# A change to a kernel

A Trainium2 kernel in raw Bass. Each change is traced through the code before it is run; then its result is given, and at the end why.

## The inputs

From the reference program:

~~~python
D_MODEL = 1024
BATCH = 1
SEQ = 1024
DEPTH = 1
DEC_BATCH = 8
DEC_SEQ = 8
PAST_LEN = 8192
PAGE_SIZE = 128
EPS = 1e-6
CONV_W = 4
LRU_WIDTH = D_MODEL
LRU_BLOCKS = 16
LRU_BLOCK = LRU_WIDTH // LRU_BLOCKS
LRU_C = 8.0
GLA_HEADS = 4
GLA_DK = D_MODEL // (2 * GLA_HEADS)
GLA_DV = D_MODEL // GLA_HEADS
GLA_RANK = 16
GLA_TAU = 16.0
GLA_CHUNK = 64
SSD_HEADS = 16
SSD_HEADDIM = D_MODEL // SSD_HEADS
SSD_WIDTH = SSD_HEADS * SSD_HEADDIM
SSD_GROUPS = 2
SSD_STATE = 64
SSD_CHUNK = 64
SSD_CONV_CH = SSD_WIDTH + 2 * SSD_GROUPS * SSD_STATE
MEM_TOKENS = 256
XA_HEADS = 4
XA_HD = D_MODEL // XA_HEADS
D_FF = 256 * (-(-(8 * D_MODEL) // (3 * 256)))
N_BRANCH = 3
IN_SIZES = (LRU_WIDTH, LRU_WIDTH,
            GLA_HEADS * GLA_DK, GLA_HEADS * GLA_DK, GLA_HEADS * GLA_DV, GLA_HEADS * GLA_DV, GLA_RANK,
            SSD_WIDTH, SSD_CONV_CH, SSD_HEADS,
            N_BRANCH * D_MODEL)
N_IN = sum(IN_SIZES)
kernel_name = 'hybrid_lru_gla_ssd_decoder_step'
~~~

The reference program's inputs, by name, type and shape:

~~~text
x_prompt: float32 [1, 1024, 1024]
x_sample: float32 [8, 8, 1024]
mem_prompt: float32 [1, 256, 1024]
state_lru_h: float32 [1, 8, 1024]
state_lru_conv: float32 [1, 8, 3, 1024]
state_gla_S: float32 [1, 8, 4, 128, 256]
state_ssd_h: float32 [1, 8, 16, 64, 64]
state_ssd_conv: float32 [1, 8, 3, 1280]
cache_mem_k: float32 [1, 8, 256, 4, 256]
cache_mem_v: float32 [1, 8, 256, 4, 256]
norm_mix: float32 [1, 1024]
w_in: float32 [1, 1024, 10528]
lru_conv_w: float32 [1, 4, 1024]
lru_conv_b: float32 [1, 1024]
lru_wa: float32 [1, 16, 64, 64]
lru_ba: float32 [1, 1024]
lru_wx: float32 [1, 16, 64, 64]
lru_bx: float32 [1, 1024]
lru_lambda: float32 [1, 1024]
w_lru_out: float32 [1, 1024, 1024]
gla_w_alpha: float32 [1, 16, 512]
gla_b_alpha: float32 [1, 512]
gla_norm: float32 [1, 256]
w_gla_out: float32 [1, 1024, 1024]
ssd_conv_w: float32 [1, 4, 1280]
ssd_conv_b: float32 [1, 1280]
ssd_dt_bias: float32 [1, 16]
ssd_a_log: float32 [1, 16]
ssd_d: float32 [1, 16]
ssd_norm: float32 [1, 1024]
w_ssd_out: float32 [1, 1024, 1024]
w_mix_out: float32 [1, 1024, 1024]
norm_xattn: float32 [1, 1024]
norm_mem: float32 [1, 1024]
w_xq: float32 [1, 1024, 1024]
w_xk: float32 [1, 1024, 1024]
w_xv: float32 [1, 1024, 1024]
w_xo: float32 [1, 1024, 1024]
norm_ffn: float32 [1, 1024]
w_ffn_gate: float32 [1, 1024, 2816]
w_ffn_up: float32 [1, 1024, 2816]
w_ffn_down: float32 [1, 2816, 1024]
norm_final: float32 [1024]
~~~

## The kernel

This version passes the check below. Parts that the changes do not touch are left out, as marked.

~~~python
from contextlib import ExitStack
import concourse.bass as bass
from concourse import mybir
F32 = mybir.dt.float32
F32R = mybir.dt.float32r
ALU = mybir.AluOpType
ACT = mybir.ActivationFunctionType
AX_X = mybir.AxisListType.X
P = 128
D = 1024
DT = D // P
LP = 1024
# ... lines 13 to 15 left out
T = LP + TS
TT = LP // P
GROUPS = [(0, 384), (384, 384), (768, 320)]
# ... lines 19 to 24 left out
CT = SCC // P
# ... lines 26 to 31 stand in the diff
WT = 1152
SLOTS = 3
GELU_C = 0.7978845608028654
C_LX, C_LG, C_Q, C_K, C_V, C_R, C_LOW = 0, 1024, 2048, 2560, 3072, 4096, 5120
C_Z, C_XBC, C_DT, C_GATE = 5136, 6160, 7440, 7456
R_CONV, R_H0, R_CW, R_CB, R_BA, R_BX, R_LAM = 0, 24, 32, 36, 37, 38, 39
R_NMIX, R_NX, R_NFFN, R_NFIN, R_NMEM, R_NSSD, R_GLA, NROW = 40, 41, 42, 43, 44, 45, 46, 47
Q_CONV, Q_CW, Q_CB, QROW = 0, 24, 28, 29
def gap_parts(b, tiles, gaps):
    parts, steps = {}, 3 * DT
    todo = [(t, g) for t in tiles for g in range(len(GROUPS))]
    at = 0
    for gap, n in gaps:
        parts[gap] = []
        while n:
            m = min(n, steps - at)
            parts[gap].append((f"og{b}_{todo[0][0]}", *todo[0], at, at + m))
            at, n = at + m, n - m
            if at == steps:
                at = 0
# ... lines 52 to 71 left out
GAPS |= gap_parts(2, range(DT), [(("q", _q, _i), 12) for _q in range(2 * TT) for _i in range(2)]
# ... lines 73 to 78 stand in the diff
                jobs.append(f"{name}:{g}")
            if first == 0 and g == 0:
                w.append(("in", C_GATE + int(name[2]) * D + t * P, f"{name}:2"))
    def banks(name, n=len(GROUPS)):
        jobs.extend(f"{name}:{g}" for g in range(n))
    def use(tiles, *names, n=len(GROUPS)):
        for name in names:
            banks(name, n)
        if len(tiles) == 2 and len(w) % SLOTS == SLOTS - 1:
            tiles = tiles[::-1]
        w.extend((*tile, f"{names[-1]}:{n - 1}") for tile in tiles)
    for c in range(TT + 1):
        if c == 2:
            jobs.extend(["pk0", "pk1"])
        banks(f"xt{c}", 2)
    def out_jobs(b, name):
        for t in range(DT):
# ... lines 96 to 104 stand in the diff
    for t in range(DT):
        if t + 1 < DT:
            use([("in", C_LX + (t + 1) * P)], f"lx{t + 1}")
# ... lines 108 to 160 left out
    banks(f"sy{q + 1}", 1)
    for i in range(2):
        gap(("s", NB + i))
# ... lines 164 to 183 stand in the diff
        if c < PAIRS:
            banks(f"sk{2 * c}", 4)
# ... lines 186 to 207 left out
WLIST, JOBS = plan()
# ... lines 209 to 218 left out
FIRST_W = {}
for _n, _tile in enumerate(WLIST):
    FIRST_W.setdefault(_tile[:2], _n)
def build(nc, ins, outs):
    I, O = ins, outs
    ctx = ExitStack()
    with ctx:
        def sb(name, shape, dt=F32):
            return ctx.enter_context(nc.sbuf_tensor(name, shape, dt))
        def sem(name):
            return ctx.enter_context(nc.semaphore(name))
# ... lines 230 to 233 left out
        def at(name, shape, dt, offset):
            return nc.alloc_sbuf_tensor_at(name, shape, dt, offset=base + offset)
        HALF = 4 * DT * T
        Hh = at("Hh", [P, DT, T], F32R, 0)
        Hl = at("Hl", [P, DT, T], F32R, HALF)
        Yh = at("Yh", [P, DT, T], F32R, 2 * HALF)
# ... lines 240 to 249 stand in the diff
        Wh = at("Wh", [P, SLOTS, DT, P], F32R, 4 * HALF + 4 * SLOTS * DT * P)
        Wr = at("Wr", [P, SLOTS, DT, P], F32, 4 * HALF)
        Wl = at("Wl", [P, SLOTS, DT, P], F32R, 4 * HALF)
        WK = sb("WK", [P, 8 * WT])
        ident = sb("ident", [P, P])
        ones = sb("ones", [P, P])
# ... lines 256 to 264 left out
        PV = sb("PV", [P, DT, NROW])
# ... lines 266 to 271 left out
        NSC = sb("NSC", [P, DT])
        LAM = sb("LAM", [P, 4, DT])
        EPSC = sb("EPSC", [P, 1])
        ST = sb("ST", [P, 48])
        def wk(i, n=WT, off=0):
            return WK[:, i * WT + off:i * WT + off + n]
        PS = ctx.enter_context(nc.psum_tensor("PS", [P, RING, 512], F32))
        PM = ctx.enter_context(nc.psum_tensor("PM", [P, 2, 512], F32))
# ... lines 280 to 314 left out
        def XW(q):
            c, g = divmod(q, 2)
# ... lines 317 to 327 stand in the diff
        Ps = at("Ps", [P, 2 * M], F32, 4 * HALF + 8 * DT * M)
        PTs = at("PTs", [P, 4, P], F32, 4 * HALF + 8 * DT * M + 8 * M)
        Os = at("Os", [P, 2 * XD], F32, 4 * HALF + 8 * DT * M + 16 * M)
# ... lines 331 to 345 left out
            return LP + LS * b - first_token(b)
# ... lines 347 to 354 stand in the diff
            return wk(1)[:, 0:T] if t % 2 == 0 else YA[:, min(t + 2, DT - 1)]
# ... lines 356 to 369 left out
        w_loaded = [sem(f"w_loaded{i}") for i in range(SLOTS)]
        w_split = sem("w_split")
        w_hi = sem("w_hi")
# ... lines 373 to 377 left out
        stored = sem("stored")
# ... lines 379 to 382 left out
        def ready(eng, name):
            i, n = JOB[name]
            eng.wait_ge(ps_ready[i], n + 1)
        def read(eng, name):
            i, n = JOB[name]
            eng.wait_ge(ps_free[i], n + 1)
        def free_bank(eng, name):
            i, n = JOB[name]
            if n:
                eng.wait_ge(ps_free[i], n)
# ... lines 393 to 411 left out
        def bank(name):
            return PS[:, JOB[name][0]]
        def done(ins, name):
            ins.then_inc(ps_ready[JOB[name][0]], 1)
# ... lines 416 to 422 stand in the diff
                sems[name] = sem(name)
            return sems[name]
# ... lines 425 to 432 left out
        def _(sp):
# ... lines 434 to 471 left out
            for n, (kind, col, _) in enumerate(WLIST):
# ... lines 473 to 479 left out
                if kind == "fd":
# ... lines 481 to 483 left out
                    sp.dma_start(dst, tile.rearrange("(k p) m -> p k m", p=P)).then_inc(w_loaded[n % SLOTS], 16)
                elif kind == "lowdt":
                    for i, start in enumerate((C_LOW, C_DT)):
                        tile = I["w_in"][0, :, start:start + 64]
                        ins = sp.dma_start(Wr[:, n % SLOTS, :, 64 * i:64 * i + 64], tile.rearrange("(k p) m -> p k m", p=P))
                        ins.then_inc(w_loaded[n % SLOTS] if i else S("dt_in"), 16)
                else:
                    tile = I[src[kind]][0, :, col:col + P]
                    sp.dma_start(Wr[:, n % SLOTS], tile.rearrange("(k p) m -> p k m", p=P)).then_inc(w_loaded[n % SLOTS], 16)
        @block.gpsimd
        def _(pool):
            chain = [0]
            def link(ins):
                chain[0] += 1
                ins.then_inc(masks, 1)
                pool.wait_ge(masks, chain[0])
# ... lines 500 to 527 left out
            def split_to(end):
                for n in range(splits[0], min(end, NW)):
# ... lines 530 to 537 stand in the diff
                splits[0] = max(splits[0], end)
            split_to(FIRST_W["in", C_Z + 7 * P] + 1 + SLOTS)
            def weight_x(q, part=None):
# ... lines 541 to 554 left out
                elif part != "skip":
                    dst = pairs(wk(5)[0:TS, g * 512:(g + 1) * 512])
                    pool.tensor_tensor(dst, x, per_head(WJ(c)), ALU.mult).then_inc(S("wx2"), 1)
# ... lines 558 to 580 left out
        def _(pe):
# ... lines 582 to 591 left out
            def fill(gap):
                for name, t, g, first, end in GAPS[gap]:
                    w = FIRST_W["in", C_GATE + int(name[2]) * D + t * P]
                    t0, n = GROUPS[g]
                    if first == 0:
                        pe.wait_ge(w_split, w + 1)
                        free_bank(pe, f"{name}:{g}")
                    for s in range(first, end):
                        L, R = ((Wh, Hh), (Wh, Hl), (Wl, Hh))[s % 3]
# ... lines 601 to 604 left out
            def project(name, w, Rh, Rl):
                pe.wait_ge(w_split, w + 1)
                for g in range(len(GROUPS)):
                    project_group(name, w, g, Rh, Rl)
            def project_by_tile(names, w, by_tile, between={}):
                pe.wait_ge(w_split, w + 2)
                for name in names:
                    for g in range(len(GROUPS)):
                        free_bank(pe, f"{name}:{g}")
                for k in range(DT):
                    if k in between:
                        between[k]()
                    pe.wait_ge(S(by_tile[0]), by_tile[1] + k + 1)
                    for j, name in enumerate(names):
                        for i, (L, R) in enumerate(((Wh, Hh), (Wh, Hl), (Wl, Hh))):
                            for g, (t0, n) in enumerate(GROUPS):
                                mm = pe.matmul(bank(f"{name}:{g}")[:, 0:n], L[:, (w + j) % SLOTS, k, :],
                                               R[:, k, t0:t0 + n], start=(k == 0 and i == 0),
# ... lines 623 to 628 stand in the diff
                for c in range(TT + 1):
# ... lines 630 to 655 left out
            def out_jobs(b, kind):
                for t in range(DT):
                    if b == 0:
                        project(f"og{b}_{t}", FIRST_W["in", C_GATE + b * D + t * P], Hh, Hl)
# ... lines 660 to 668 stand in the diff
                for k in range(DT):
                    if k % 4 == 0:
                        free_bank(pe, f"{name}:{k // 4}")
                    mm = turn(bank(f"{name}:{k // 4}")[:, k % 4 * P:(k % 4 + 1) * P], MR[:, i, k * P:(k + 1) * P], P)
                    if k % 4 == 3:
                        done(mm, f"{name}:{k // 4}")
# ... lines 675 to 695 left out
            pe.wait_ge(w_split, 2)
# ... lines 697 to 985 left out
# ... lines 986 to 1006 stand in the diff
                    free_bank(pe, f"{name}:{m}")
                    for t in range(4):
                        mm = turn(bank(f"{name}:{m}")[:, t * P:(t + 1) * P], src[:, t, m * P:(m + 1) * P], P)
                    done(mm, f"{name}:{m}")
            for t in range(DT):
                name, w = f"mx{t}", FIRST_W["mix", t * P]
                pe.wait_ge(w_split, w + 1)
                if t == 0:
                    for g in range(3):
                        free_bank(pe, f"mx0:{g}")
                    for k in range(DT):
                        pe.wait_ge(S("mi_lo"), k + 1)
# ... lines 1019 to 1022 left out
                for g in range(3):
# ... lines 1024 to 1027 left out
                    for c in range(3 * g, 3 * g + 3):
                        n = P if c < TT else TS
# ... lines 1030 to 1053 stand in the diff
                    read(pe, f"xq{DT - 1}:2")
# ... lines 1055 to 1154 left out
            for a in range(2):
                read(pe, f"xv{TT - 1}:{a}")
# ... lines 1157 to 1175 stand in the diff
                if c:
                    e = c - 1
                    pe.wait_ge(S("f_lo"), 2 * c)
                    for t in range(DT):
                        name = f"fd{e}_{t}"
                        w = FIRST_W["fd", (e, t // 4)]
                        pe.wait_ge(w_split, w + 1)
                        for g, (t0, n) in enumerate(GROUPS):
                            free_bank(pe, f"{name}:{g}")
                            for k in range(2):
                                for i, (L, R) in enumerate(((Wh, Fh), (Wh, Fl), (Wl, Fh))):
                                    lhsT = L[:, w % SLOTS].rearrange("p (k a) m -> p k (a m)", k=2)[:, k, t % 4 * P:(t % 4 + 1) * P]
                                    mm = pe.matmul(bank(f"{name}:{g}")[:, 0:n], lhsT, R[:, e % 2, k, t0:t0 + n],
                                                   start=(k == 0 and i == 0), stop=(k == 1 and i == 2))
                            done(mm, f"{name}:{g}")
# ... lines 1191 to 1197 stand in the diff
                name = f"yt{c}"
# ... lines 1199 to 1207 left out
        def _(act):
            chain = [0]
            def link(ins):
                chain[0] += 1
                ins.then_inc(act_chain, 1)
                act.wait_ge(act_chain, chain[0])
# ... lines 1214 to 1222 left out
            def store(dst, src):
                n_stores[0] += 1
                act.dma_start(dst, src).then_inc(stored, 16)
# ... lines 1226 to 1237 left out
            def copy_gates(gap):
                for name, t, g, first, end in GAPS[gap]:
# ... lines 1240 to 1246 left out
                    if g == 2:
# ... lines 1248 to 1253 stand in the diff
                    act.dma_start(merged[b, t], wk(4 + t % 2)[:, 0:T]).then_inc(S(f"m_put{t % 2}"), 16)
# ... lines 1255 to 1258 left out
                    act.dma_start(wk(2 + t % 2)[:, 0:T], merged[b - 1, t]).then_inc(S(f"m_get{t % 2}"), 16)
# ... lines 1260 to 1265 stand in the diff
                        link(act.activation(KVh[:, DT - 1, 0:D], MR[:, i], ACT.Square, accum_out=ST[:, 30 + i:31 + i]))
                    act.activation(ST[:, 30:32], ST[:, 30:32], ACT.Sqrt, bias=EPSC[:], scale=1.0 / D)\
                        .then_inc(S("act_step"), 1)
                if b > 0:
                    branch_done(act, b)
                    if b == 2:
                        act.dma_start(MR, I["mem_prompt"][0].rearrange("(m p) f -> p m f", p=P)).then_inc(S("mem_in"), 16)
                    get_gate(0)
                    get_gate(1)
                    for t in range(DT):
                        act.wait_ge(S(f"m_get{t % 2}"), 32 * ((b - 1) * DT // 2 + t // 2 + 1))
# ... lines 1277 to 1288 stand in the diff
                    else:
                        branch_done(act, b)
                    all_groups(f"og{b}_{t}", wk(t % 2), ACT.Tanh, scale=0.5)
                    if t:
                        put(t - 1)
# ... lines 1294 to 1299 stand in the diff
                if c == 0:
# ... lines 1301 to 1308 left out
            def roots_x(c):
# ... lines 1310 to 1314 left out
                act.activation(ST[0:n, c:c + 1], ST[0:n, c:c + 1], ACT.Sqrt, bias=EPSC[0:n],
                               scale=1.0 / D).then_inc(S("x_std"), 1)
# ... lines 1317 to 1325 left out
            act.activation(LAM[:, 0], LAM[:, 0], ACT.Exp, scale=-1.0).then_inc(S("act_step"), 1)
# ... lines 1327 to 1346 left out
            for t in range(DT):
                act.activation(wk(6)[:, 0:T], GB(t), ACT.Square).then_inc(S("g_sq"), 1)
# ... lines 1349 to 1354 left out
                act.activation(wk(2)[:, 0:T], wk(2)[:, 0:T], ACT.Exp, bias=NSC[:, t:t + 1],
                               scale=NSC[:, t:t + 1]).then_inc(S("a"), 1)
                all_groups(f"li{t}", wk(4), ACT.Tanh, bias=SC[:, t, 2:3], scale=0.5)
                act.wait_ge(S("g_inner"), t + 1)
                act.activation(wk(6)[:, 0:T], wk(6)[:, 0:T], ACT.Tanh, scale=GELU_C).then_inc(S("g_tanh"), 1)
                act.wait_ge(S("u_var"), t + 1)
                act.activation(wk(3)[:, 0:T], wk(3)[:, 0:T], ACT.Sqrt, scale=0.25).then_inc(S("u_mult"), 1)
# ... lines 1362 to 1670 left out
            act.wait_ge(stored, 16 * n_stores[0])
# ... lines 1672 to 1686 left out
            act.activation(YI[1][0:TS], PM[0:TS, 1, :], ACT.Copy).then_inc(S("act_step"), 1)
# ... lines 1688 to 1700 left out
            def load_xt(t):
                cols = slice(t * P, (t + 1) * P)
                act.dma_start(XT[:, t % 2, 0:TT], I["x_prompt"][0, :, cols].rearrange("(c p) f -> p c f", p=P))\
# ... lines 1704 to 1778 stand in the diff
            def probs(c):
# ... lines 1780 to 1784 left out
                for h in range(XH):
                    ins = act.activation(Pr(c)[0:n, h * M:(h + 1) * M],
                                         bank(f"{name}:{h // 2}")[0:n, h % 2 * M:(h % 2 + 1) * M], ACT.Exp, bias=ST[0:n, 32 + 4 * (c % 2) + h:33 + 4 * (c % 2) + h],
                                         scale=XD ** -0.5,
# ... lines 1789 to 1863 left out
            for k in range(DT):
# ... lines 1865 to 1874 stand in the diff
                    name = f"fg{c}_{i}"
# ... lines 1876 to 1879 left out
                    act.activation(wk(q % 4)[:, 0:T], wk(4 + q % 2)[:, 0:T], ACT.Tanh, scale=0.5).then_inc(S("f_th"), 1)
                    act.wait_ge(S("f_h"), q + 1)
# ... lines 1882 to 1884 left out
            for t in range(DT):
# ... lines 1886 to 1892 stand in the diff
            act.wait_ge(S("nrm_rs"), 1)
            for c in range(TT + 1):
# ... lines 1895 to 1898 left out
                for a in range(2):
                    ready(act, f"{name}:{a}")
                    freed(act.activation(wk(c % 2)[0:n, 512 * a:512 * a + 512], bank(f"{name}:{a}")[0:n], ACT.Copy,
                                         scale=ST[0:n, c:c + 1]), f"{name}:{a}")
# ... lines 1903 to 1908 left out
            act.wait_ge(stored, 16 * n_stores[0])
        @block.vector
        def _(dve):
            chain = [0]
            def link(ins):
                chain[0] += 1
                ins.then_inc(dve_chain, 1)
                dve.wait_ge(dve_chain, chain[0])
            def stt(out, in0, scalar, in1, op0, op1):
                return dve.scalar_tensor_tensor(out=out, in0=in0, scalar=scalar, in1=in1, op0=op0, op1=op1)
            MUL, ADD, SUB = ALU.mult, ALU.add, ALU.subtract
            def lo_sum(t):
                dve.wait_ge(S("mi_hi"), t + 1)
                dve.tensor_tensor(Hl[:, t], wk(4 + t % 2)[:, 0:T], Hh[:, t].bitcast(F32), SUB).then_inc(S("mi_lo"), 1)
            def scale_memory():
                dve.wait_ge(S("act_step"), STEP["mem_std"])
                link(dve.reciprocal(ST[:, 30:32], ST[:, 30:32]))
                for i in range(2):
                    dve.tensor_scalar(MR[:, i], MR[:, i], ST[:, 30 + i:31 + i], None, MUL).then_inc(S("mem_scaled"), 1)
            def weigh_memory():
                ready(dve, "mt1:1")
                for i in range(2):
                    name = f"mt{i}"
                    for a in range(2):
                        ready(dve, f"{name}:{a}")
                        ins = dve.tensor_tensor(MRT[:, i, 4 * a:4 * a + 4],
                                                bank(f"{name}:{a}").rearrange("p (k m) -> p k m", k=4),
# ... lines 1936 to 1941 stand in the diff
# ... lines 1942 to 1954 left out
                    else:
                        dve.wait_ge(S(f"m_get{t % 2}"), 32 * ((b - 1) * DT // 2 + t // 2 + 1))
# ... lines 1957 to 1967 stand in the diff
                                 (seqs(dst), lambda k: xin_s[:, :, k:k + LS])):
                    link(dve.tensor_scalar(out, src(0), taps[0], bias, MUL, ADD))
# ... lines 1970 to 1974 left out
            dve.memset(EPSC[:], EPS).then_inc(S("dve_step"), 1)
# ... lines 1976 to 2035 left out
            for t in range(DT):
# ... lines 2037 to 2044 left out
                stt(TZ, U, 1.0, TZ, ADD, MUL).then_inc(S("u_var"), 1)
# ... lines 2046 to 2359 left out
            scale_y(q + 1)
# ... lines 2361 to 2385 stand in the diff
            for k in range(1, DT):
# ... lines 2387 to 2400 stand in the diff
                if c >= 2:
                    read(dve, f"xs{c - 2}:1")
                mx = ST[0:n, 32 + 4 * (c % 2):36 + 4 * (c % 2)]
# ... lines 2404 to 2407 left out
                dve.tensor_scalar(mx, mx, -(XD ** -0.5), None, MUL).then_inc(S("x_max"), 1)
            def probs(c):
# ... lines 2410 to 2415 left out
                dve.tensor_tensor(p, p, bc(sums, M), MUL).then_inc(S("x_p"), 1)
# ... lines 2417 to 2432 left out
            def sample_maxima(j):
# ... lines 2434 to 2436 left out
                dve.tensor_scalar(mx, mx, -(XD ** -0.5), None, MUL).then_inc(S("sp_max"), 1)
            def sample_probs(j):
# ... lines 2439 to 2442 left out
                dve.tensor_tensor(p, p, bc(sums, M), MUL).then_inc(S("sp_p"), 1)
# ... lines 2444 to 2488 left out
            for k in range(DT):
# ... lines 2490 to 2498 stand in the diff
            for c in range(FC + 1):
                for i in range(2 if c < FC else 0):
                    q = 2 * c + i
                    h = wk(q % 4)[:, 0:T]
                    z = wk(4 + q % 2)[:, 0:T]
# ... lines 2504 to 2510 stand in the diff
                        name = f"fu{c}_{i}:{g}"
                        ready(dve, name)
# ... lines 2513 to 2519 stand in the diff
                    for t in range(DT):
                        add_to_x(f"fd{c - 1}_{t}", t)
                        if c == FC and t:
                            gain(t - 1)
                            if t >= 2:
# ... lines 2525 to 2531 stand in the diff
         ("p_gla_S", (1, 1, GH, DK, DV)), ("p_ssd_h", (1, 1, SH, HD, NS)), ("p_ssd_conv", (1, 1, HIST, SCC)),
         ("p_mem_k", (1, 1, M, XH, XD)), ("p_mem_v", (1, 1, M, XH, XD)), ("s_lru_h", (1, NB, D)),
# ... lines 2534 to 2541 left out
def kernel(**inputs):
# ... lines 2543 to 2549 left out
    outs = {name: nc.dram_tensor(f"out_{name}", shape, F32, kind="ExternalOutput").ap() for name, shape in _OUTS}
# ... lines 2551 to 2553 left out
~~~

## The check

Each version is built for the chip and then run in the instruction-level simulator with its race detector on. The run must end, and the outputs must be finite and agree with the reference within bounds. A version can fail by a data race, a semaphore race, a deadlock, NaN or inf, wrong values, a read of memory that it has not written, or a refusal by the build. The simulator fills memory that was never written with NaN and refuses most reads of bytes that still belong to an earlier tile. The race detector takes semaphore waits and drains, with what follows from them, as order. Queue order serves between TensorE's matmuls and transposes, except in the row-tile case below; on another engine it does not order a compute instruction's write after an earlier compute instruction's read, whatever the distance. It also counts as data races, when nothing orders them, two engines on one PSUM bank and 32-partition quadrant, reads included; two matmuls from different row tiles of one tiling mode into one bank and quadrant; and two Pool instructions in which different Q7 cores both read or both write the same 16 partitions, the cores being counted from each operand's start partition. A wait on an engine's compute instruction covers its earlier compute instructions. Most reads of SBUF or PSUM bytes last written under another tensor's name are refused, padding included.

## Change 1, to the kernel above

~~~diff
--- before.py
+++ after.py
@@ -26,6 +26,9 @@
 M = 256
 XH, XD = 4, 256
 PAIRS = NB // 2
+MEM_JOBS = [(kind, t) for kind in ("mk", "mv") for t in range(DT)]
+MEM_BEHIND = [f"ob2_{t}" for t in range(2, DT - 1)] + [f"mx{t}" for t in range(DT)] + [f"xq{t}" for t in range(1, 4)]
+MEM_JOB = dict(zip(MEM_BEHIND, MEM_JOBS))
 FF = 2816
 FT = FF // P
 FC = FT // 2
@@ -73,6 +76,10 @@
                   + [(("s", _b), 12) for _b in range(NB)] + [(("s", NB), 48), (("s", NB + 1), 48)])
 def plan():
     w, jobs = [], []
+    def memory(behind):
+        if behind in MEM_JOB:
+            kind, t = MEM_JOB[behind]
+            use([("x" + kind[1], t * P)], f"{kind}{t}", n=1)
     def gap(key):
         for name, t, g, first, end in GAPS[key]:
             if first == 0:
@@ -96,9 +103,11 @@
             if b == 0:
                 use([("in", C_GATE + b * D + t * P)], f"og{b}_{t}")
             use([(name, t * P)], f"ob{b}_{t}")
-            if b == 2 and t == 3:
-                banks("mt0", 2)
-                banks("mt1", 2)
+            if b == 2:
+                if t == 0:
+                    banks("mt0", 2)
+                    banks("mt1", 2)
+                memory(f"ob2_{t}")
     use([("in", C_LX)], "lx0")
     use([("in", C_LG)], "lg0")
     jobs[-6:] = [f"{name}:{g}" for g in range(3) for name in ("lx0", "lg0")]
@@ -164,20 +173,16 @@
     out_jobs(2, "ssd_out")
     for t in range(DT):
         use([("mix", t * P)], f"mx{t}")
-        use([("xk", t * P)], f"mk{t}", n=1)
-    for t in range(DT):
-        use([("xv", t * P)], f"mv{t}", n=1)
-        if t == 0:
-            banks("kt0", 2)
-        if t == 1:
-            banks("xn")
-        if t == 2:
-            banks("kt1", 2)
-        if t == 3:
+        if t == DT - 1:
             banks("vt0", 2)
-    banks("vt1", 2)
+        memory(f"mx{t}")
+        if t in (1, 3):
+            banks(f"kt{t // 2}", 2)
     for t in range(DT):
         use([("xq", t * P)], f"xq{t}")
+        memory(f"xq{t}")
+        if t == 4:
+            banks("vt1", 2)
     banks("xs0", 2)
     for c in range(TT):
         banks(f"xp{c}", 2)
@@ -240,10 +245,12 @@
         Yl = at("Yl", [P, DT, T], F32R, 3 * HALF)
         YA = at("YA", [P, 2 * DT, T], F32, 2 * HALF)
         X = at("X", [P, DT, T], F32, 2 * HALF)
-        XT = at("XT", [P, 2, TT + 1, P], F32, 3 * HALF + 24 * D)
-        MNh = at("MNh", [P, DT, M], F32R, 3 * HALF)
-        MNl = at("MNl", [P, DT, M], F32R, 3 * HALF + 4 * DT * M)
-        KM = at("KM", [P, 2, D], F32, 3 * HALF + 8 * DT * M)
+        XT = at("XT", [P, 2, TT + 1, P], F32, 3 * HALF)
+        KM = at("KM", [P, 2, D], F32, 3 * HALF + 8 * (TT + 1) * P)
+        MNh = at("MNh", [P, DT, M], F32R, 4 * HALF - 8 * DT * M)
+        MNl = at("MNl", [P, DT, M], F32R, 4 * HALF - 4 * DT * M)
+        MAh = at("MAh", [P, DT, M], F32R, 4 * (DT - 2) * T)
+        MAl = at("MAl", [P, DT, M], F32R, HALF + 4 * (DT - 2) * T)
         Q = at("Q", [P, DT, T], F32, 3 * HALF)
         Fh = at("Fh", [P, 2, 2, T], F32R, 3 * HALF)
         Fl = at("Fl", [P, 2, 2, T], F32R, 3 * HALF + 16 * T)
@@ -317,11 +324,11 @@
             if g == 0:
                 return Yhf[:, 4:8, c * P:(c + 1) * P]
             return wk(5, 512, 512).rearrange("p (k w) -> p k w", k=4)
-        VF = wk(7, D).rearrange("p (k m) -> p k m", k=4)
+        VF = wk(0, D).rearrange("p (k m) -> p k m", k=4)
         MV = WK[:, 2 * WT:2 * WT + 2 * D].rearrange("p (m f) -> p m f", m=2)
         MR = WK[:, 6 * WT:6 * WT + 2 * D].rearrange("p (m f) -> p m f", m=2)
         MRT = WK[:, 6 * WT:6 * WT + 2 * D].rearrange("p (m k t) -> p m k t", m=2, k=DT)
-        KT_m = WK[:, 0:DT * M].rearrange("p (k m) -> p k m", k=DT)
+        KT_m = WK[:, 6 * WT:6 * WT + DT * M].rearrange("p (k m) -> p k m", k=DT)
         KVh = at("KVh", [P, DT, T], F32, 0)
         KVl = at("KVl", [P, DT, T], F32, HALF)
         KTs = at("KTs", [P, 2, DT, M], F32, 4 * HALF)
@@ -347,8 +354,8 @@
         def Pr(c):
             return wk(4 + c % 2, D)
         def PrT(c):
-            return wk(6 + c % 2, D).rearrange("p (k t) -> p k t", k=DT)
-        SQ = wk(6)[:, 0:T]
+            return wk(c % 2, D).rearrange("p (k t) -> p k t", k=DT)
+        SQ = [wk(i)[:, 0:T] for i in (1, 6, 6)]
         NSUM, NSQ = DT + 1, DT + 2
         SUM_GROUPS = [(0, 512), (512, 512), (1024, 64)]
         def XC(t):
@@ -416,7 +423,6 @@
         def freed(ins, name):
             ins.then_inc(ps_free[JOB[name][0]], 1)
         n_stores = [0]
-        n_kv = [0]
         sems = {}
         def S(name):
             if name not in sems:
@@ -530,8 +536,7 @@
                     pool.wait_ge(w_loaded[n % SLOTS], 16 * (n // SLOTS + 1))
                     if WLIST[n][0] == "lowdt":
                         pool.wait_ge(S("dt_in"), 16)
-                    if WLIST[n][0] != "xv":
-                        pool.tensor_copy(Wh[:, n % SLOTS], Wr[:, n % SLOTS]).then_inc(w_hi, 1)
+                    pool.tensor_copy(Wh[:, n % SLOTS], Wr[:, n % SLOTS]).then_inc(w_hi, 1)
                     pool.wait_ge(w_hi, n + 1)
                     pool.tensor_tensor(Wl[:, n % SLOTS], Wr[:, n % SLOTS], Wh[:, n % SLOTS].bitcast(F32),
                                        ALU.subtract).then_inc(w_split, 1)
@@ -623,6 +628,20 @@
                                                stop=(k == DT - 1 and i == 2))
                                 if k == DT - 1 and i == 2:
                                     done(mm, f"{name}:{g}")
+            def project_memory(behind, Rh, Rl):
+                if behind not in MEM_JOB:
+                    return
+                kind, t = MEM_JOB[behind]
+                name, w = f"{kind}{t}:0", FIRST_W["x" + kind[1], t * P]
+                pe.wait_ge(w_split, w + 1)
+                pe.wait_ge(S("mem_hi"), 2 if Rh is MAh else 3)
+                pe.wait_ge(S("mem_lo"), 2 if Rh is MAh else 3)
+                free_bank(pe, name)
+                for k in range(DT):
+                    for i, (L, R) in enumerate(((Wh, Rh), (Wh, Rl), (Wl, Rh))):
+                        mm = pe.matmul(bank(name)[:, 0:M], L[:, w % SLOTS, k, :], R[:, k, :],
+                                       start=(k == 0 and i == 0), stop=(k == DT - 1 and i == 2))
+                done(mm, name)
             def project_tokens(name, w, Ah=Hh, Al=Hl):
                 pe.wait_ge(w_split, w + 2)
                 slots = slice(w % SLOTS, w % SLOTS + 2) if w % SLOTS < SLOTS - 1 else slice(0, SLOTS, SLOTS - 1)
@@ -660,9 +679,11 @@
                     if t == 0:
                         branch_done(pe, b)
                     project(f"ob{b}_{t}", FIRST_W[kind, t * P], Yh, Yl)
-                    if b == 2 and t == 3:
-                        turn_memory(0)
-                        turn_memory(1)
+                    if b == 2:
+                        if t == 0:
+                            turn_memory(0)
+                            turn_memory(1)
+                        project_memory(f"ob2_{t}", MAh, MAl)
             def turn_memory(i):
                 name = f"mt{i}"
                 pe.wait_ge(S("mem_scaled"), 2)
@@ -986,21 +1007,6 @@
             turn_y(q + 1)
             fill(("s", NB + 1))
             out_jobs(2, "ssd_out")
-            def sum_up(i, name):
-                for g, (t0, n) in enumerate(GROUPS):
-                    pe.wait_ge(S("nrm_sum"), NSUM * i + DT - 2 + g + 1)
-                    free_bank(pe, f"{name}:{g}")
-                    done(pe.matmul(bank(f"{name}:{g}")[:, 0:n], ones[:], SQ[:, t0:t0 + n], start=True, stop=True),
-                         f"{name}:{g}")
-            def project_memory(name, w):
-                name = f"{name}:0"
-                pe.wait_ge(w_split, w + 1)
-                free_bank(pe, name)
-                for k in range(DT):
-                    for i, (L, R) in enumerate(((Wh, MNh), (Wh, MNl), (Wl, MNh))):
-                        mm = pe.matmul(bank(name)[:, 0:M], L[:, w % SLOTS, k, :], R[:, k, :],
-                                       start=(k == 0 and i == 0), stop=(k == DT - 1 and i == 2))
-                done(mm, name)
             def turn_kv(name, src, last):
                 read(pe, f"{last}:0")
                 for m in range(2):
@@ -1030,24 +1036,27 @@
                         mm = pe.matmul(bank(f"{name}:{g}")[:, c % 3 * P:c % 3 * P + n], XT[0:n, t % 2, c, :],
                                        ident[0:n, 0:n], start=False, stop=True, skip_group_check=True)
                     done(mm, f"{name}:{g}")
-                pe.wait_ge(S("mem_lo"), 2)
-                project_memory(f"mk{t}", FIRST_W["xk", t * P])
-            for t in range(DT):
+                if t == DT - 1:
+                    turn_kv("vt0", VF, "mv3")
+                project_memory(f"mx{t}", MNh, MNl)
+                if t in (1, 3):
+                    turn_kv(f"kt{t // 2}", KT_m[:, 2 * t - 2:2 * t + 2], f"mk{2 * t + 1}")
+            def sum_norm(i, parts):
+                for part in parts:
+                    t0, n = SUM_GROUPS[part]
+                    pe.wait_ge(S("nrm_sum"), NSUM * (i + 1))
+                    if part == 2:
+                        pe.wait_ge(S("nrm_std"), 3 * i + 1)
+                    pe.matmul(PM[:, part % 2, 0:n], ones[:], SQ[i][:, t0:t0 + n], start=True, stop=True)\
+                        .then_inc(S("nrm_mm"), 1)
+            project_by_tile(("xq0", "xq1"), FIRST_W["xq", 0], ("nrm_lo", 0),
+                            {3: lambda: sum_norm(0, (0, 1)), 5: lambda: sum_norm(0, (2,))})
+            for t in range(1, DT):
+                if t > 1:
+                    project(f"xq{t}", FIRST_W["xq", t * P], Hh, Hl)
+                project_memory(f"xq{t}", MNh, MNl)
                 if t == 4:
-                    read(pe, "vt0:1")
-                project_memory(f"mv{t}", FIRST_W["xv", t * P])
-                if t == 0:
-                    turn_kv("kt0", KT_m[:, 0:4], "mk3")
-                if t == 1:
-                    sum_up(0, "xn")
-                if t == 2:
-                    turn_kv("kt1", KT_m[:, 4:8], f"mk{DT - 1}")
-                if t == 3:
-                    turn_kv("vt0", VF, "mv3")
-            turn_kv("vt1", VF, f"mv{DT - 1}")
-            project_by_tile(("xq0", "xq1"), FIRST_W["xq", 0], ("nrm_lo", 0))
-            for t in range(2, DT):
-                project(f"xq{t}", FIRST_W["xq", t * P], Hh, Hl)
+                    turn_kv("vt1", VF, f"mv{DT - 1}")
             def scores(c):
                 name = f"xs{c}"
                 if c == 0:
@@ -1157,19 +1166,11 @@
             read(pe, f"sw{PAIRS - 1}:0")
             for t in range(DT):
                 project(f"xo{t}", FIRST_W["xo", t * P], Hh, Hl)
-            def sum_norm(parts):
-                for i in parts:
-                    t0, n = SUM_GROUPS[i]
-                    pe.wait_ge(S("nrm_sum"), NSUM * 2)
-                    if i == 2:
-                        pe.wait_ge(S("nrm_std"), 1)
-                    pe.matmul(PM[:, i % 2, 0:n], ones[:], SQ[:, t0:t0 + n], start=True, stop=True)\
-                        .then_inc(S("nrm_mm"), 1)
             for c in range(FC + 1):
                 if c < FC:
                     if c == 0:
                         project_by_tile(("fg0_0", "fu0_0"), FIRST_W["fg", 0], ("nrm_lo", DT),
-                                        {3: lambda: sum_norm((0, 1)), 5: lambda: sum_norm((2,))})
+                                        {3: lambda: sum_norm(1, (0, 1)), 5: lambda: sum_norm(1, (2,))})
                     for i in range(1 if c == 0 else 0, 2):
                         for kind in ("fg", "fu"):
                             project(f"{kind}{c}_{i}", FIRST_W[kind, (2 * c + i) * P], Hh, Hl)
@@ -1191,7 +1192,7 @@
             pe.wait_ge(S("nrm_sum"), NSUM * 3)
             for c in range(TT + 1):
                 n = P if c < TT else TS
-                mm = pe.matmul(PM[0:n, 0, c:c + 1], SQ[:, c * P:c * P + n], ones[:, 0:1], start=True, stop=True)
+                mm = pe.matmul(PM[0:n, 0, c:c + 1], SQ[2][:, c * P:c * P + n], ones[:, 0:1], start=True, stop=True)
             mm.then_inc(S("nrm_mm"), 1)
             for c in range(TT + 1):
                 n = P if c < TT else TS
@@ -1248,6 +1249,15 @@
                         for i in range(3):
                             read(act, f"{name}:{i}")
                         act.dma_start(gates[0, t], stage(t)).then_inc(S(f"m_put{t % 2}"), 16)
+            def copy_product(behind):
+                kind, t = MEM_JOB[behind]
+                if (kind, t) == ("mv", 4):
+                    ready(act, "vt0:1")
+                dst = KT_m[:, t] if kind == "mk" else VF[:, t % 4]
+                ready(act, f"{kind}{t}:0")
+                if (kind, t) == ("mk", 0):
+                    act.wait_ge(S("mem_lo"), 2)
+                freed(act.activation(dst, bank(f"{kind}{t}:0")[:, 0:M], ACT.Copy), f"{kind}{t}:0")
             def out_jobs(b):
                 def put(t):
                     act.wait_ge(S("m_new"), b * DT + t + 1)
@@ -1260,6 +1270,11 @@
                 def hi_sum(t):
                     act.wait_ge(S("m_new"), b * DT + t + 1)
                     act.activation(Hh[:, t], wk(4 + t % 2)[:, 0:T], ACT.Copy).then_inc(S("mi_hi"), 1)
+                def mem_hi():
+                    for i in range(2):
+                        for a in range(2):
+                            read(act, f"mt{i}:{a}")
+                        act.activation(MAh[:, :, i * P:(i + 1) * P], MRT[:, i], ACT.Copy).then_inc(S("mem_hi"), 1)
                 def memory_root():
                     act.wait_ge(S("mem_in"), 16)
                     for i in range(2):
@@ -1277,12 +1292,17 @@
                         act.activation(wk(t % 2)[:, 0:T], wk(t % 2)[:, 0:T], ACT.Tanh, scale=0.5).then_inc(S("og_th"), 1)
                         if t and b == 1:
                             put(t - 1)
-                        elif t:
+                        elif t and t < DT - 1:
                             hi_sum(t - 1)
                         if t and t + 1 < DT:
                             get_gate(t + 1)
-                        if b == 2 and t == 1:
-                            memory_root()
+                        if b == 2:
+                            if t == 0:
+                                memory_root()
+                            if t == 1:
+                                mem_hi()
+                            if f"ob2_{t - 1}" in MEM_JOB:
+                                copy_product(f"ob2_{t - 1}")
                 for t in range(DT if b == 0 else 0):
                     if t >= 2:
                         read(act, f"ob{b}_{t - 2}:2")
@@ -1294,6 +1314,11 @@
                 if b < 2:
                     put(DT - 1)
                     return
+                ready(act, f"ob2_{DT - 1}:2")
+                act.wait_ge(S("mem_lo"), 2)
+                act.activation(MNh[:], MAh[:], ACT.Copy).then_inc(S("mem_hi"), 1)
+                act.wait_ge(S("mem_hi"), 3)
+                hi_sum(DT - 2)
                 hi_sum(DT - 1)
             for c in range(3):
                 act.dma_start(XS(c), x_rows(c)).then_inc(S(f"x_in{c}"), 16)
@@ -1704,75 +1729,55 @@
                     .then_inc(S(f"xt_in{t % 2}"), 16)
                 act.dma_start(XT[0:TS, t % 2, TT], I["x_sample"].rearrange("b l f -> (b l) f")[:, cols])\
                     .then_inc(S(f"xt_in{t % 2}"), 16)
-            ready(act, f"ob2_{DT - 1}:2")
             load_xt(0)
             load_xt(1)
             def square(i, k):
                 if k >= 3:
                     act.wait_ge(S("nrm_sum"), NSUM * i + k - 2)
                 if k < DT - 1:
-                    act.activation(wk(4 + k % 2)[:, 0:T] if k else SQ, X[:, k], ACT.Square).then_inc(S("nrm_sq"), 1)
+                    act.activation(wk(4 + k % 2)[:, 0:T] if k else SQ[i], X[:, k], ACT.Square).then_inc(S("nrm_sq"), 1)
                     return
                 for t0, n in GROUPS:
                     act.activation(wk(4 + k % 2)[:, t0:t0 + n], X[:, k, t0:t0 + n], ACT.Square).then_inc(S("nrm_sq"), 1)
-            def roots(name):
-                for g, (t0, n) in enumerate(GROUPS):
-                    ready(act, f"{name}:{g}")
-                    freed(act.activation(SQ[:, t0:t0 + n], bank(f"{name}:{g}")[:, 0:n], ACT.Sqrt, bias=EPSC[:],
-                                         scale=1.0 / D), f"{name}:{g}")
-            for i in range(2):
-                for a in range(2):
-                    read(act, f"mt{i}:{a}")
-                act.activation(MNh[:, :, i * P:(i + 1) * P], MRT[:, i], ACT.Copy).then_inc(S("mem_hi"), 1)
-            def copy_product(name, dst):
-                ready(act, f"{name}:0")
-                freed(act.activation(dst, bank(f"{name}:0")[:, 0:M], ACT.Copy), f"{name}:0")
+            def roots(i):
+                for part, (t0, n) in enumerate(SUM_GROUPS):
+                    act.wait_ge(S("nrm_mm"), 3 * i + part + 1)
+                    act.activation(SQ[i][:, t0:t0 + n], PM[:, part % 2, 0:n], ACT.Sqrt, bias=EPSC[:], scale=1.0 / D)\
+                        .then_inc(S("nrm_std"), 1)
             def hi_scaled(k, row):
                 act.activation(Hh[:, k], X[:, k], ACT.Copy, scale=PV[:, k, row:row + 1]).then_inc(S("nrm_hi"), 1)
+            def copy_turned_kv(name, dst):
+                for m in range(2):
+                    ready(act, f"{name}:{m}")
+                    freed(act.activation(dst[:, m], bank(f"{name}:{m}"), ACT.Copy), f"{name}:{m}")
             for t in range(DT):
                 all_groups(f"mx{t}", X[:, t], ACT.Copy)
                 if t + 2 < DT:
                     load_xt(t + 2)
-                if t == 0:
-                    act.wait_ge(S("mem_lo"), 2)
+                if t == 1:
+                    act.wait_ge(S("mi_lo"), DT)
                 square(0, t)
-                copy_product(f"mk{t}", KT_m[:, t])
-            def hi_weights(n):
-                act.wait_ge(w_loaded[n % SLOTS], 16 * (n // SLOTS + 1))
-                act.wait_ge(w_hi, n)
-                act.activation(Wh[:, n % SLOTS], Wr[:, n % SLOTS], ACT.Copy).then_inc(w_hi, 1)
-            def copy_turned_kv(name, dst):
-                for m in range(2):
-                    ready(act, f"{name}:{m}")
-                    freed(act.activation(dst[:, m], bank(f"{name}:{m}"), ACT.Copy), f"{name}:{m}")
-            w0 = FIRST_W["xv", 0]
-            for t in range(SLOTS):
-                hi_weights(w0 + t)
-            for t in range(DT):
-                if t == 4:
-                    ready(act, "vt0:1")
-                copy_product(f"mv{t}", VF[:, t % 4])
-                if t + SLOTS < DT:
-                    hi_weights(w0 + t + SLOTS)
-                hi_scaled(t, R_NX)
-                if t == 0:
-                    copy_turned_kv("kt0", KM[:, :, 0:512])
-                if t == 1:
-                    roots("xn")
-                if t == 2:
-                    copy_turned_kv("kt1", KM[:, :, 512:D])
-                    for m in range(2):
-                        read(act, f"kt0:{m}")
-                        read(act, f"kt1:{m}")
-                    store(O["p_mem_k"][0, 0].rearrange("(m p) h d -> p m (h d)", p=P), KM[:])
+                if t == DT - 1:
+                    hi_scaled(0, R_NX)
+                    copy_turned_kv("vt0", MV[:, :, 0:512])
+                copy_product(f"mx{t}")
+                if t in (1, 3):
+                    copy_turned_kv(f"kt{t // 2}", KM[:, :, t // 2 * 512:t // 2 * 512 + 512])
                 if t == 3:
-                    copy_turned_kv("vt0", MV[:, :, 0:512])
+                    for i in range(4):
+                        read(act, f"kt{i // 2}:{i % 2}")
+                    act.dma_start(O["p_mem_k"][0, 0].rearrange("(m p) h d -> p m (h d)", p=P), KM[:])\
+                        .then_inc(S("mem_in"), 16)
+            for k in range(1, DT):
+                hi_scaled(k, R_NX)
+            roots(0)
+            for t in range(1, 4):
+                copy_product(f"xq{t}")
             copy_turned_kv("vt1", MV[:, :, 512:D])
-            for m in range(2):
-                read(act, f"vt0:{m}")
-                read(act, f"vt1:{m}")
+            for i in range(4):
+                read(act, f"vt{i // 2}:{i % 2}")
             store(O["p_mem_v"][0, 0].rearrange("(m p) h d -> p m (h d)", p=P), MV)
-            n_kv[0] = n_stores[0]
+            act.wait_ge(S("mem_in"), 32)
             for t in range(DT):
                 for g in range(len(GROUPS)):
                     read(act, f"xq{t}:{g}")
@@ -1865,10 +1870,8 @@
                 hi_scaled(k, R_NFFN)
                 if k == 2:
                     square(1, DT - 1)
-            for i, (t0, n) in enumerate(SUM_GROUPS):
-                act.wait_ge(S("nrm_mm"), i + 1)
-                act.activation(SQ[:, t0:t0 + n], PM[:, i % 2, 0:n], ACT.Sqrt, bias=EPSC[:], scale=1.0 / D)\
-                    .then_inc(S("nrm_std"), 1)
+            act.wait_ge(stored, 16 * n_stores[0])
+            roots(1)
             for c in range(FC):
                 for i in range(2):
                     q = 2 * c + i
@@ -1886,7 +1889,7 @@
                 for g in range(3):
                     read(act, f"fd{FC - 1}_{t}:{g}")
                 square(2, t)
-            act.wait_ge(S("nrm_mm"), 4)
+            act.wait_ge(S("nrm_mm"), 7)
             act.activation(ST[:, 0:TT], PM[:, 0, 0:TT], ACT.Sqrt, bias=EPSC[:], scale=1.0 / D)
             act.activation(ST[0:TS, TT:TT + 1], PM[0:TS, 0, TT:TT + 1], ACT.Sqrt, bias=EPSC[0:TS], scale=1.0 / D)\
                 .then_inc(S("nrm_std"), 1)
@@ -1936,6 +1939,8 @@
                                                 PV[:, 4 * a:4 * a + 4, R_NMEM:R_NMEM + 1].broadcast_to([P, 4, P]), MUL)
                         freed(ins, f"{name}:{a}")
             def out_jobs(b):
+                if b == 2:
+                    scale_memory()
                 for t in range(DT):
                     th = wk(t % 2)
                     for g, (t0, n) in enumerate(GROUPS):
@@ -1957,11 +1962,15 @@
                         stt(wk(4 + t % 2)[:, 0:T], th[:, 0:T], 0.5, wk(2 + t % 2)[:, 0:T], MUL, ADD)\
                             .then_inc(S("m_new"), 1)
                     if b == 2:
-                        lo_sum(t)
-                        if t == 2:
-                            scale_memory()
-                        if t == 3:
+                        if t < DT - 2:
+                            lo_sum(t)
+                        if t == 0:
                             weigh_memory()
+                            for i in range(2):
+                                dve.wait_ge(S("mem_hi"), i + 1)
+                                dve.tensor_tensor(MAl[:, :, i * P:(i + 1) * P], MRT[:, i],
+                                                  MAh[:, :, i * P:(i + 1) * P].bitcast(F32), SUB)\
+                                    .then_inc(S("mem_lo"), 1)
             def conv(xin_p, xin_s, dst, taps, bias, hist, tail):
                 link(dve.tensor_copy(xin_s[:, :, 0:HIST], hist))
                 for out, src in ((dst[:, 0:LP], lambda k: xin_p[:, k:k + LP]),
@@ -2361,25 +2370,26 @@
             split_y(q)
             split_y(q + 1)
             out_jobs(2)
-            for i in range(2):
-                dve.wait_ge(S("mem_hi"), i + 1)
-                dve.tensor_tensor(MNl[:, :, i * P:(i + 1) * P], MRT[:, i],
-                                  MNh[:, :, i * P:(i + 1) * P].bitcast(F32), SUB).then_inc(S("mem_lo"), 1)
+            ready(dve, f"ob2_{DT - 1}:2")
+            dve.tensor_copy(MNl[:], MAl[:]).then_inc(S("mem_lo"), 1)
+            dve.wait_ge(S("mem_lo"), 3)
+            for t in range(DT - 2, DT):
+                lo_sum(t)
             def add_square(i, k):
                 if k >= 2:
                     dve.wait_ge(S("nrm_sum"), NSUM * i + k - 1)
                 if k < DT - 1:
                     dve.wait_ge(S("nrm_sq"), NSQ * i + k + 1)
-                    dve.tensor_tensor(SQ, SQ, wk(4 + k % 2)[:, 0:T], ADD).then_inc(S("nrm_sum"), 1)
+                    dve.tensor_tensor(SQ[i], SQ[i], wk(4 + k % 2)[:, 0:T], ADD).then_inc(S("nrm_sum"), 1)
                     return
                 for g, (t0, n) in enumerate(GROUPS):
                     dve.wait_ge(S("nrm_sq"), NSQ * i + k + g + 1)
-                    dve.tensor_tensor(SQ[:, t0:t0 + n], SQ[:, t0:t0 + n], wk(4 + k % 2)[:, t0:t0 + n], ADD)\
+                    dve.tensor_tensor(SQ[i][:, t0:t0 + n], SQ[i][:, t0:t0 + n], wk(4 + k % 2)[:, t0:t0 + n], ADD)\
                         .then_inc(S("nrm_sum"), 1)
-            def inverses(name):
-                for g, (t0, n) in enumerate(GROUPS):
-                    read(dve, f"{name}:{g}")
-                    link(dve.reciprocal(SQ[:, t0:t0 + n], SQ[:, t0:t0 + n]))
+            def inverses(i):
+                for part, (t0, n) in enumerate(SUM_GROUPS):
+                    dve.wait_ge(S("nrm_std"), 3 * i + part + 1)
+                    link(dve.reciprocal(SQ[i][:, t0:t0 + n], SQ[i][:, t0:t0 + n]))
             def lo_scaled(i, k, row):
                 dve.wait_ge(S("nrm_hi"), DT * i + k + 1)
                 stt(Hl[:, k], X[:, k], PV[:, k, row:row + 1], Hh[:, k].bitcast(F32), MUL, SUB).then_inc(S("nrm_lo"), 1)
@@ -2387,14 +2397,13 @@
                 add_square(0, k)
             for k in range(DT):
                 lo_scaled(0, k, R_NX)
-                if k == 3:
-                    inverses("xn")
-            dve.wait_ge(stored, 16 * n_kv[0])
+            inverses(0)
+            dve.wait_ge(S("mem_in"), 32)
             for t in range(DT):
                 for g, (t0, n) in enumerate(GROUPS):
                     name = f"xq{t}:{g}"
                     ready(dve, name)
-                    freed(dve.tensor_tensor(Q[:, t, t0:t0 + n], bank(name)[:, 0:n], SQ[:, t0:t0 + n], MUL), name)
+                    freed(dve.tensor_tensor(Q[:, t, t0:t0 + n], bank(name)[:, 0:n], SQ[0][:, t0:t0 + n], MUL), name)
             def maxima(c):
                 n = P if c < TT else TS
                 name = f"xs{c}"
@@ -2490,9 +2499,7 @@
                 lo_scaled(1, k, R_NFFN)
                 if k == 2:
                     add_square(1, DT - 1)
-            for i, (t0, n) in enumerate(SUM_GROUPS):
-                dve.wait_ge(S("nrm_std"), i + 1)
-                link(dve.reciprocal(SQ[:, t0:t0 + n], SQ[:, t0:t0 + n]))
+            inverses(1)
             def gain(t):
                 dve.wait_ge(S("nrm_sq"), 2 * NSQ + (t + 1 if t < DT - 1 else NSQ))
                 dve.tensor_scalar(X[:, t], X[:, t], PV[:, t, R_NFIN:R_NFIN + 1], None, MUL).then_inc(S("gained"), 1)
@@ -2504,7 +2511,7 @@
                     for g, (t0, n) in enumerate(GROUPS):
                         name = f"fg{c}_{i}:{g}"
                         ready(dve, name)
-                        freed(dve.tensor_tensor(z[:, t0:t0 + n], bank(name)[:, 0:n], SQ[:, t0:t0 + n], MUL), name)
+                        freed(dve.tensor_tensor(z[:, t0:t0 + n], bank(name)[:, 0:n], SQ[1][:, t0:t0 + n], MUL), name)
                     dve.wait_ge(S("f_th"), q + 1)
                     link(stt(h, h, 1.0, z, ADD, MUL))
                     for g, (t0, n) in enumerate(GROUPS):
@@ -2513,7 +2520,7 @@
                         freed(stt(h[:, t0:t0 + n], h[:, t0:t0 + n], 0.5, bank(name)[:, 0:n], MUL, MUL), name)
                     for g in range(3):
                         read(dve, f"fu{c}_{i}:{g}")
-                    dve.tensor_tensor(h, h, SQ, MUL).then_inc(S("f_h"), 1)
+                    dve.tensor_tensor(h, h, SQ[1], MUL).then_inc(S("f_h"), 1)
                     dve.wait_ge(S("f_hi"), q + 1)
                     dve.tensor_tensor(Fl[:, c % 2, i], h, Fh[:, c % 2, i].bitcast(F32), SUB).then_inc(S("f_lo"), 1)
                 if c:
@@ -2525,7 +2532,7 @@
                                 add_square(2, t - 1)
             add_square(2, DT - 1)
             gain(DT - 1)
-            dve.wait_ge(S("nrm_std"), 4)
+            dve.wait_ge(S("nrm_std"), 7)
             dve.reciprocal(ST[:, 0:TT], ST[:, 0:TT])
             dve.reciprocal(ST[0:TS, TT:TT + 1], ST[0:TS, TT:TT + 1]).then_inc(S("nrm_rs"), 1)
 _OUTS = [("y_prompt", (1, LP, D)), ("y_sample", (NB, LS, D)), ("p_lru_h", (1, 1, D)), ("p_lru_conv", (1, 1, HIST, D)),
~~~

### Trace

1. The hunks, in order.
- Tables `MEM_JOBS`, `MEM_BEHIND`, `MEM_JOB`; `plan()` gains `memory`. The banks and weight order of mk, mv, kt, vt, mt move, and `banks("xn")` goes.
- Addresses: XT, KM, MNh, MNl move inside the 3*HALF half; MAh and MAl are new, over Hh and Hl.
- VF goes to wk(0), KT_m to wk(6), PrT to wk(0)/wk(1), and SQ becomes a list on wk(1), wk(6), wk(6).
- `n_kv` goes; Pool splits the xv weights itself.
- PE: `project_memory`, the earlier `turn_memory`, `sum_norm(i, parts)` inside `project_by_tile`.
- ACT: `copy_product`, `mem_hi`, an earlier `memory_root`, the MAh-to-MNh copy, `roots(i)`, the KM store on `mem_in`.
- DVE: early `scale_memory` and `weigh_memory`, MAl, the MNl copy, late `lo_sum(6)` and `lo_sum(7)`, `inverses(i)`, counts of 7.

2. Do the two orders of jobs agree? MEM_BEHIND has 5 + 8 + 3 = 16 names for 16 jobs. mk0–mk4 stand behind ob2_2–ob2_6, mk5–mk7 behind mx0–mx2, mv0–mv4 behind mx3–mx7, mv5–mv7 behind xq1–xq3. In the plan mx7 is followed by vt0 and then mv4; PE calls `turn_kv("vt0", VF, "mv3")` before `project_memory(f"mx{t}"...)`. At mx1 and mx3 the memory job precedes kt0 and kt1 on both sides. vt1 follows xq4 on both. The weights xq0, xq1, xv5 are consecutive and fill three slots, so `w + 2` suits the pair.

3. Do the new addresses collide? T = 1088 from GROUPS, and HALF = 4*8*1088 = 34816. Relative to 3*HALF, XT is 0..9216, KM 9216..17408, MNh 18432..26624, MNl 26624..34816. MAh is 26112..34304 in Hh, inside tiles 6 and 7. VF ends at 1024 of wk(0)'s 1152 floats; KT_m takes 2048 of the 2304 in wk(6) and wk(7). No live pair overlaps by place alone.

4. Is MAh written over Hh while PE or ACT still uses it? `memory_root` squares into `KVh[:, DT - 1, 0:D]`, also tile 7, at t = 0; `mem_hi` follows at t = 1. PE's last fills for og2 precede `out_jobs(2, ...)`, and `mem_hi` waits `read(act, f"mt{i}:{a}")`, whose DVE frees follow PE's turns, hence those fills. ACT's square is earlier, but ACT's gate copies of og2 need those products ready; their full body is left out. The square's order before `mem_hi` follows from `act_step`, `scale_memory` and mt.

5. Does the early memory start deadlock? DVE opens with `scale_memory()`, waiting for `mem_std`. ACT at t = 0 needs only DMA data before its Tanh, then runs `memory_root`. PE finishes ob2_0, and `turn_memory` waits for `mem_scaled` 2. DVE at t = 0 frees ob2_0 before weighing, so mt1's last bank becomes available. `lo_sum(0)` needs `mi_hi` 1, which ACT issues at t = 1 before `mem_hi()`. DVE then weighs and waits `mem_hi` 1 and 2. The circle does not close.

6. Middle trip, t = 3: PE's mk0 waits `mem_hi` 2 and `mem_lo` 2. ACT runs `hi_sum(2)`, then `copy_product("ob2_2")`, which waits mk0 ready and `mem_lo` 2 before writing KT_m over MRT. DVE's reads of MRT are done at `mem_lo` 2, and it waited for ACT's own reads. The overwrite is ordered.

7. Last trip: `t < DT - 1` gives hi_sum(0..5) in the loop. With lo_sum(6) moved out, what orders DVE's read of wk(5) in `lo_sum(5)` before its write at t = 7? Before the change, lo_sum(6) waited on an ACT step behind `m_new` 23. Now the chain is by banks. PS and PM share eight banks, so RING is at most 6; the jobs run ob2_6:0..2, mk4:0, ob2_7:0..2. At ring size 6, which the six banks of `project_by_tile` also need, ob2_7:2 reuses ob2_6:0. PE waits for DVE's free of it, issued after lo_sum(5), and DVE waits for ob2_7:2 before that write. The order survives, assuming the ring assignment in the left-out lines is cyclic.

8. Does the restore of tiles 6 and 7 come after the MA reads? ACT waits `ready(act, f"ob2_{DT - 1}:2")`, which covers PE's mk4, and `mem_lo` 2, then copies MAh to MNh. It waits `mem_hi` 3 before `hi_sum(6)`. DVE does the same with `mem_lo` 3 before `lo_sum(6)`. hi_sum and lo_sum rewrite both tiles in full under Hh and Hl, so no MA bytes remain for mx0. MNh and MNl lie over Yl, which PE has finished. Both copies are elementwise SBUF moves of values already rounded.

9. mx phase: `load_xt(0)` stands after that same wait, so dropping its own wait loses nothing. square(0,0) writes wk(1); ACT has mx0 ready, behind PE's `mi_lo` 8, so DVE is done with wk(0), wk(1), wk(4), wk(5). VF in wk(0): mv0–mv3 are copied at mx3–mx6, vt0 waits `read(pe, "mv3:0")`, and mv4 waits `ready(act, "vt0:1")`. kt0 waits mk3, kt1 waits mk7; all are copied earlier on ACT.

10. Norm counts: nrm_sum is 6 + 3 = 9 = NSUM. PE at k = 3 writes PM banks 0 and 1; at k = 5 it waits nrm_std 1 before bank 0 is reused. ACT's `roots(0)` follows its hi_scaled loop, so PE can reach k = 5. Round 1 waits 3*1 + 1 = 4; the final matmul gives nrm_mm 7 and nrm_std 7. Before round 1, DVE's xq reads behind nrm_std 3 cover round 0's last PM read. The PSUM collision rule in the Trainium skill, two engines on one bank and quadrant, is kept for round 0 by these waits.

11. Q covers all of 3*HALF. Does it hit MNh while mv5–mv7 still read it? Q[:, t] is t*4352 onwards, so Q[:, 4], at 17408..21760, is the first to reach MNh. It waits xq4 ready, issued after mv7 on PE. Tiles 2 and 3 reach KM, and DVE waits `mem_in` 32 first. XT's last reader is mx7.

12. Removed waits: `n_kv` protected KM, now covered by mem_in. The MV store is covered by `act.wait_ge(stored, ...)` before ACT first writes FFN data into wk(2). `hi_weights` and Pool's exception go together, so w_hi counts one per weight. PrT(1) over SQ[0] comes after ACT has waited for every xq read; PrT(0) over VF comes after vt1. SQ[1] over KT_m follows PE's scores. Left-out uses of wk(0), wk(1), wk(6) by the sample attention cannot be seen.

13. No fault stands. The riskiest new access is MAh inside Hh tiles 6 and 7, closed by the wait on `ob2_7:2` and by `act.wait_ge(S("mem_hi"), 3)`. What remains is the wk(5) order of step 7 and the unseen WK users. The forecast is a pass.

Verdict before the run: it passes the check (chance of passing: 79 in 100).

### Result

The version passed the check. It also gave the right result on a Trainium2 chip.

## Why change 1 passed

A near version failed with a data race:

~~~text
RaceCondition: Single-core race (core 0)
WRITE(WK) without proper synchronization with prior op READ(WK) that updates stored to 176, but this WRITE only waited on stored >= 160. The prior op is SDMA packets on HWDGE queue of Activation (qActDynamicHW) engines 0,1,2,3,4,5,6,7,8,9,10,11,12,13,14,15 (#289 on engine 0).
Prior Instruction I-23092 : ACT DMACopy wait:S[ps_free4]>=119 out=[dt.float32@out_p_mem_v_set:[[1024, 128], [131072, 2], [1, 1024]]] in=[dt.float32@WK_set+2304:[[9216, 128], [1024, 2], [1, 1024]]] queue=qActDynamicHW mode=Copy oob_is_err=True cce_op=AluOpType.bypass single_packet=False ant_dge_precooked=True  update:S[stored]+=16
[cut]
~~~

From that version to this one:

~~~diff
--- before.py
+++ after.py
@@ -1871,4 +1871,5 @@
                 if k == 2:
                     square(1, DT - 1)
+            act.wait_ge(stored, 16 * n_stores[0])
             roots(1)
             for c in range(FC):
~~~

The easiest place to break is the lifetime of MV. `store(O["p_mem_v"][0, 0]...` reads WK from element 2304, which is 2 × 1152, for 2048 elements, so it covers most of wk(2) and wk(3).

The old kernel guarded both memory stores with `dve.wait_ge(stored, 16 * n_kv[0])`. The change removes `n_kv`, moves the KM store to `mem_in`, and leaves DVE with `dve.wait_ge(S("mem_in"), 32)`. That wait covers KM only. The added `act.wait_ge(stored, 16 * n_stores[0])` before `roots(1)` covers MV. The FFN's first write to wk(2) follows it on ACT: the Tanh into `wk(q % 4)` at q = 2.

The near version differs by exactly that wait. Its message names I-23092, reading `WK_set+2304` into `out_p_mem_v_set` and raising `stored` to 176, against a WRITE that had waited only for 160, one store short. The message does not name the writing instruction; that Tanh is the likely one.

The deciding rule is the check's: semaphore waits give order. The Trainium skill's DMA page agrees that only the full completion increment shows that a DMA is done. The new wait asks for the whole total.

The trace in hindsight. The forecast was right. Step 12 decided it: it named the removed `n_kv` guard, its split into `mem_in` for KM and the new `stored` wait for MV, and wk(2) as the place at risk. Step 13 ranked MAh as the riskiest access, while the near version failed at the MV store.

Step 7 rested on a cyclic ring assignment, step 4 on gate copies whose body is left out, and step 12 left the sample attention's use of wk(0), wk(1) and wk(6) open. The pass settles these doubts for the simulator, and the chip run gave the right result.

To carry over. When one wait that guarded two DMA stores is removed and one store moves to its own semaphore, check that the other store still has a full-count wait before the next write to its source buffer.
